# A change to a kernel

A Trainium2 kernel in raw Bass. Each change is traced through the code before it is run; then its result is given, and at the end why.

## The inputs

From the reference program:

~~~python
D_MODEL = 1024
BATCH = 1
SEQ = 1024
DEPTH = 1
DEC_BATCH = 8
DEC_SEQ = 1
PAST_LEN = 8192
PAGE_SIZE = 128
D_ATTN = D_MODEL // 2
D_CONV = D_MODEL // 2
N_HEADS = 8
HEAD_DIM = D_ATTN // N_HEADS
N_KV_HEADS = N_HEADS
N_IDX_HEADS = 8
IDX_DIM = 64
TOPK_MAX = 256
CONV_W = 31
N_BUCKETS = 32
MAX_DISTANCE = 128
Q_BLOCK = 128
EPS = 1e-6
D_IN_PROJ = 2 * D_ATTN + 2 * N_KV_HEADS * HEAD_DIM + N_IDX_HEADS * IDX_DIM + IDX_DIM + N_IDX_HEADS + 3 * D_CONV
kernel_name = "hymba_dsa_conformer_decode_step"
_drawn_inputs = setup_inputs
def setup_inputs(seed: int = 0) -> dict:
    key = jax.random.key(seed)
    ks = jax.random.split(key, 20)
    n_pages = PAST_LEN // PAGE_SIZE
    n_phys = (DEC_BATCH * n_pages * 5) // 4
    nrm = jax.random.normal
    f32 = jnp.float32
    x_prompt = nrm(ks[0], (BATCH, SEQ, D_MODEL), f32)
    x_sample = nrm(ks[1], (DEC_BATCH, DEC_SEQ, D_MODEL), f32)
    cache_k = nrm(ks[2], (DEPTH, n_phys, PAGE_SIZE, N_KV_HEADS, HEAD_DIM), f32)
    cache_v = nrm(ks[3], (DEPTH, n_phys, PAGE_SIZE, N_KV_HEADS, HEAD_DIM), f32)
    cache_k_idx = nrm(ks[4], (DEPTH, n_phys, PAGE_SIZE, IDX_DIM), f32)
    state_conv = 0.5 * nrm(ks[5], (DEPTH, DEC_BATCH, CONV_W - 1, D_CONV), f32)
    page_table = jax.random.permutation(ks[6], n_phys)[:DEC_BATCH * n_pages].reshape(DEC_BATCH, n_pages).astype(jnp.int32)
    rel_bias = 0.5 * nrm(ks[7], (N_BUCKETS, N_HEADS), f32)
    norm_g = 1.0 + 0.05 * nrm(ks[8], (DEPTH, D_MODEL), f32)
    w_in = nrm(ks[9], (DEPTH, D_MODEL, D_IN_PROJ), f32) * (D_MODEL ** -0.5)
    q_norm_g = 1.0 + 0.05 * nrm(ks[10], (DEPTH, HEAD_DIM), f32)
    k_norm_g = 1.0 + 0.05 * nrm(ks[11], (DEPTH, HEAD_DIM), f32)
    dw_w = nrm(ks[12], (DEPTH, CONV_W, D_CONV), f32) * (CONV_W ** -0.5)
    dw_b = 0.02 * nrm(ks[13], (DEPTH, D_CONV), f32)
    ln_g = 1.0 + 0.05 * nrm(ks[14], (DEPTH, D_CONV), f32)
    ln_b = 0.02 * nrm(ks[15], (DEPTH, D_CONV), f32)
    w_out = nrm(ks[16], (DEPTH, D_ATTN + D_CONV, D_MODEL), f32) * ((D_ATTN + D_CONV) ** -0.5)
    return {'x_prompt': x_prompt, 'x_sample': x_sample, 'cache_k': cache_k, 'cache_v': cache_v,
            'cache_k_idx': cache_k_idx, 'state_conv': state_conv, 'page_table': page_table,
            'rel_bias': rel_bias, 'norm_g': norm_g, 'w_in': w_in, 'q_norm_g': q_norm_g,
            'k_norm_g': k_norm_g, 'dw_w': dw_w, 'dw_b': dw_b, 'ln_g': ln_g, 'ln_b': ln_b,
            'w_out': w_out}
def setup_inputs(seed=0):
    import zlib
    import numpy as np
    out = dict(_drawn_inputs(seed))
    spreads = {}
    factors = {'rel_bias': 3.054, 'q_norm_g': 8.0, 'dw_b': 5.588, 'ln_g': 3.714, 'ln_b': 8.0}
    for name, (base, spread) in spreads.items():
        noise = np.random.default_rng([zlib.crc32(name.encode()), seed]).standard_normal(out[name].shape)
        drawn = base * np.exp(spread * noise) if base else spread * noise
        out[name] = jnp.asarray(drawn.astype(out[name].dtype))
    for name, factor in factors.items():
        out[name] = (out[name] * factor).astype(out[name].dtype)
    return out
~~~

## The kernel

This version passes the check below. Parts that the changes do not touch are left out, as marked.

~~~python
import concourse.bass as bass
from concourse import mybir
F32 = mybir.dt.float32
BF16 = mybir.dt.bfloat16
U16 = mybir.dt.uint16
U32 = mybir.dt.uint32
I32 = mybir.dt.int32
ALU = mybir.AluOpType
ACT = mybir.ActivationFunctionType
AXX = mybir.AxisListType.X
P = 128
D = 1024
KC = D // P
SEQ = 1024
NT = SEQ // P
NB = 8
ROWS = SEQ + NB
H = 8
# ... lines 19 to 21 left out
PAST = 8192
PAGE = 128
NPAGE = PAST // PAGE
SEGS = 16
SEG = PAST // SEGS
CW = 31
# ... lines 28 to 37 left out
def bucket_edges():
# ... lines 39 to 43 left out
    b = np.where(n < 16, n, np.minimum(large, NBK - 1))
    return b, [int(np.argmax(b >= m)) for m in range(NBK)]
def constants():
# ... lines 47 to 50 left out
    parts["mean"] = np.full((P, P), 1.0 / DA)
# ... lines 52 to 54 left out
    parts["segbase"] = ((p % SEGS) * SEG)[:, None]
# ... lines 56 to 99 left out
        before = [(self.ds[u], self.n[u]) for u in self.units if self.n[u] and self.units[u] & self.units[unit]]
# ... lines 101 to 103 left out
    def full(self, tag):
        u, n = self.at[tag]
        return self.fs[u], n
# ... lines 107 to 113 left out
def build(nc, offs, x_prompt, x_sample, cache_k, cache_v, cache_ki, state_conv, page_table, rel_bias, norm_g,
# ... lines 115 to 120 left out
    def region(nbytes):
        o = at[0]
        at[0] += (nbytes + 31) // 32 * 32
        return o
# ... lines 125 to 129 left out
    def sb(name, shape, dt, off=None):
        return nc.alloc_sbuf_tensor_at(name, shape, dt, offset=region(nbytes(shape, dt)) if off is None else off)
    rXT = region(KC * ROWS * 4)
    rW = region(2 * KC * 512 * 4)
    rQK = region(2 * 4 * SEQ * 4)
    rV = region(NT * 512 * 4)
    rQI = region(4 * SEQ * 4)
    rGC = region(4 * SEQ * 4)
    rU = region(4 * (CW - 1 + SEQ) * 4)
    rSC = region(4480 * 4)
    rKI = region(SEQ * 4)
    rTP = region(H * BAND * 4)
    rKV = region(8256)
# ... lines 143 to 168 left out
    stN = sb("stN", [120, 2, 512], F32, rGC + 8192)
# ... lines 170 to 175 left out
    conv = uT[:, :, CW - 1:CW - 1 + SEQ]
# ... lines 177 to 187 left out
    junk = sb("junk", [P, SEQ], BF16, rKV + 4096)
    srow = sb("srow", [NB, 512], F32, rKV + 6176)
    KVr = sb("KVr", [P, 3, 512], F32, rKV)
    dE = sb("dE", [P, SEG + 1], F32, rQK)
    dC = sb("dC", [P, SEG + 1], F32, rQK + 2080)
    dM = sb("dM", [P, SEG + 1], F32, rQK + 4160)
    OH = sb("OH", [P, 2, TOPK], F32, rQK + 6240)
    OA = sb("OA", [P, TOPK], F32, rQK + 8288)
    iota = sb("iota", [P, TOPK], F32, rQK + 9312)
    rbB = sb("rbB", [P, NBK, H], F32, rQK + 10336)
    ge = sb("ge", [P, 16, NBK + 1], F32, rQK)
    ohb = sb("ohb", [P, 16, NBK], F32, rQK + 2144)
    pv3 = sb("pv3", [P, 16, NBK], F32, rQK + 11360)
    Pm = sb("Pm", [P, 3, 1024], F32, rXT)
    PTs = sb("PTs", [P, 4, 1024], F32, rXT + 12288)
    prod = sb("prod", [P, 512], F32, rXT + 28672)
    stP = sb("stP", [P, 240], F32, rXT + 30720)
    Pn = sb("Pn", [P, 2, NB, 32], F32, rXT + 28672)
    LG = sb("LG", [P, 2, NB, H], F32, rXT + 31680)
    kat = [rKI]
    def sk(name, shape, dt):
        o = kat[0]
        kat[0] += (nbytes(shape, dt) + 31) // 32 * 32
        assert kat[0] <= rKI + SEQ * 4
        return sb(name, shape, dt, o)
    rQZ = region(4 * P * 4)
    qz = sb("qz", [P, 2, 2, P], F32, rQZ)
    resid = [sb("resid0", [P, 512], F32, rQZ), sb("resid1", [P, 512], F32, rKV + 6144)]
    zq = sb("zq", [NB, 512], F32, rQZ)
    vrow = sb("vrow", [P, 512], F32, rSC + 12800)
    vslot = [KVr[:, 0, :], KVr[:, 1, :], KVr[:, 2, :], vrow[:, :]]
    mcum = sb("mcum", [P, SEQ], U16, rQZ)
    SD = sb("SD", [P, SEG + 1], F32)
    NC = offs["selnew"][0]
    Cc = sb("Cc", [P, NC], F32)
    def const(k, rows=P):
        a, n = offs[k]
        return Cc[0:rows, a:a + n]
    ident = const("ident")
    rb = sb("rb", [NBK, H], F32)
    rb0 = sb("rb0", [NB, H], F32)
    gqB = sb("gqB", [P, 2, HD], F32)
    ss = sb("ss", [P, 16], F32)
    rst = sb("rst", [P, 16], F32)
    rtm = sb("rtm", [P, 16], F32)
    nss = sb("nss", [P, 8], F32)
    nrs = sb("nrs", [P, 8], F32)
    ntm = sb("ntm", [P, 8], F32)
    wI = sb("wI", [P, NT, 8], F32)
    sT = sb("sT", [P, 4, 4, NB], F32)
    sx = sb("sx", [P, 4, NB], F32)
    wS = sb("wS", [NB, 8], F32)
    sn = sb("sn", [NB, 16], F32)
    ptN = sb("ptN", [P, 4], I32)
    pageI = sb("pageI", [P, 4], I32)
    pageF = sb("pageF", [P, 4], F32)
    pidx = sb("pidx", [P, 8, 4], U32)
    PTf = sb("PTf", [P, 5], F32)
    chw = sb("chw", [P, 4, CW + 3], F32)
    thr = sb("thr", [P, 8], U32)
    cand = sb("cand", [P, 8], U32)
# ... lines 249 to 267 left out
    cS = sk("cS", [P, 4, NB], F32)
    cSq = sk("cSq", [P, 4, NB], F32)
    rS = sk("rS", [P, 2, NB], F32)
    sums = sk("sums", [P, NT * H], F32)
    mn = sk("mn", [P, 4], F32)
# ... lines 273 to 283 left out
    plan = PsumPlan(nc, units)
# ... lines 285 to 339 left out
    st_in = sem("st_in")
    made = {n: sem(n) for n in (
        "equals_counted", "chosen_counted", "rank_selectors", "cache_rows", "own_key_flags", "key_bias", "decode_u", "decode_conv", "own_logit",
        "logits", "logit_max", "logits_exp", "probs", "probs_cleared", "own_value", "row_masked", "row_scales", "keys_used")}
# ... lines 344 to 347 left out
    at_ready = sem("at_ready")
    row_sums = sem("row_sums")
    lnc = sem("ln_centered")
    lnq = sem("ln_squared")
    lnn = sem("ln_normed")
    lna = sem("ln_act")
    mixc_done = sem("mixc_done")
    x_again = [sem(f"x_again{i}") for i in range(2)]
    y_out = [sem(f"y_out{i}") for i in range(2)]
    NORMED = [("k", t) for t in range(NT + 1)] + [("q", t) for t in list(range(NT - 1, -1, -1)) + [NT]]
    ROW_GROUPS = ["qi", "v"]
    THIRD = ROWS // 3
    PIECES = 12
    QI_PIECES = [2, 5, 8, 11, 0, 1, 3, 4, 6, 7, 9, 10]
    def piece_rows(m):
        a = m % 3 * THIRD
        return a, min(THIRD, SEQ - a)
    RANKED = [(b, tl) for tl in range(2) for par in range(2) for b in range(par, NB, 2)]
    STEPS = [(i, h) for i in range(NT - 1, -1, -1) for h in range(H)]
    INDEX_STEPS = [(i, h) for i in range(2, NT) for h in range(H)]
    DURING_SEARCH = [("v", m) for m in range(9)] + [("ga", m) for m in range(PIECES)] + [("gc", m) for m in range(PIECES)]
    BITS = 31
    ACT_BLOCKS = (7, 6, 4, 2)
    DVE_BLOCKS = (5, 3)
# ... lines 372 to 378 stand in the diff
    Y_ADD = [Y_FROM + (8 * u + 7) // Y_RATE + 1 for u in range(YEARLY)]
    def cached_before(n):
        return min(8, (n + 1) // 5)
    def evacuated_after(r):
        return min(len(DURING_SEARCH), (r + 1) * 33 // 32)
    def zn_stored(n):
        return 16 * sum(1 for j in range(n % 2, n + 1, 2) if NORMED[j][0] == "k")
    block = nc.Block()
    block.__enter__()
    @block.tensor
    def _(pe):
        seen = {}
        def wait(s, v):
            if seen.get(s.name, 0) < v:
                seen[s.name] = v
                pe.wait_ge(s, v)
        def begin(tag, unit):
            for s, v in plan.take(tag, unit):
                wait(s, v)
            return pt(tag)
        def mm(out, lhsT, rhs, start=True, stop=True):
            return nc.tensor.matmul(out, lhsT, rhs, start=start, stop=stop)
        def tr(out, in_, n=P):
            return nc.tensor.transpose(out, in_, ident[0:n, 0:n])
        wait(const_in, 16)
        for t in range(NT):
            wait(x_normed, t + 1)
            for half in range(2):
                o = begin(("xt", t, half), f"b{(2 * t + half) % 4}")
# ... lines 408 to 411 left out
        o = begin(("xt", NT, 0), "b4")
# ... lines 413 to 416 left out
        o = begin("chw", "b5")
# ... lines 418 to 421 left out
        def natural(g, t):
# ... lines 423 to 427 left out
            rows = P if t < NT else NB
            o = begin(("z", g, t), f"b{ring[0] % 4}")
            ring[0] += 1
            for k in range(KC):
                last = mm(o[0:rows, 0:n], xT[:, k, t * P:t * P + rows], W[:, gi % 2, k, 0:n], k == 0, k == KC - 1)
            last.then_inc(plan.fill_sem(("z", g, t)), 1)
        def transposed(g, m):
# ... lines 435 to 437 left out
            o = begin(("zt", g, m), f"b{ring[0] % 4}")
# ... lines 439 to 442 left out
        def back_to_rows(g):
            for m in range(2, PIECES, 3):
                wait(*plan.drained(("zt", g, m)))
            o = begin(("z", g, NT), f"b{ring[0] % 4}")
# ... lines 447 to 450 left out
        def ki_transpose(t):
            wait(*plan.drained(("z", "kw", t)))
            o = begin(("kt", t), f"b{4 + t % 2}")
# ... lines 454 to 460 left out
        o = begin("tp", "b4")
        mm(o[0:H, 0:FW], rb[0:NBK, 0:H], oneh[:, :]).then_inc(plan.fill_sem("tp"), 1)
        def last_rows(c):
            wait(u_done, 3 * c + 3)
            o = begin("cp", "b6") if c == 0 else pt("cp")
# ... lines 466 to 473 left out
        def index_operands():
            wait(srow_done, 1)
            o = begin("Qb", "b4")
# ... lines 477 to 484 left out
            o = begin("Wb", "b5")
            mm(o[:, 0:16], wrep[:].rearrange("b a h -> b (a h)"), const("selpb", NB)).then_inc(plan.fill_sem("Wb"), 1)
        def own_score():
            wait(snew_ready, 1)
            o = begin("sn", "b6")
            mm(o[:, 0:1], selnew[:, :], sn[:, 8:9]).then_inc(plan.fill_sem("sn"), 1)
        for j, m in enumerate(QI_PIECES):
# ... lines 492 to 496 left out
            if j == 5:
                wait(made["decode_u"], 1)
                o = begin("urow", "b7")
# ... lines 500 to 506 left out
        def weigh(n):
            wait(drelu_done, n + 1)
            wait(*plan.drained("Wb"))
            o = begin(("dw", n), "b7")
            mm(o[0:16, :], Wb[:, n // 2].rearrange("p a b -> p (a b)"), drelu[:, n % 2, :]).then_inc(plan.fill_sem(("dw", n)), 1)
        def cached(n):
            wait(qb_ready, 1)
            o = begin(("ds", n), f"b{4 + n % 2}")
# ... lines 515 to 529 left out
        for n, (i, h) in enumerate(INDEX_STEPS):
            wait(qz_ready, n + 1)
            begin(("ix", i, h), ("SA", "SB")[n % 2])
# ... lines 533 to 547 left out
        def equal_before():
            wait(made["equals_counted"], 1)
            o = begin("eqoff", "b6")
            mm(o[:, 0:1], const("strict"), dC[:, SEG:SEG + 1]).then_inc(plan.fill_sem("eqoff"), 1)
        def chosen_before():
            wait(made["chosen_counted"], 1)
            o = begin("off", "b7")
            mm(o[:, 0:1], const("strict"), dC[:, SEG:SEG + 1]).then_inc(plan.fill_sem("off"), 1)
        def rank_row(s):
# ... lines 557 to 559 left out
            o = begin(("gr", s), f"b{6 + s % 2}")
            mm(o[:, :], OH[r:r + 32, b % 2, tl * P:(tl + 1) * P], dM[r:r + 32, 0:SEG]).then_inc(plan.fill_sem(("gr", s)), 1)
        def rank_pages(q):
            o = begin(("pages", q), f"b{6 + q % 2}")
# ... lines 564 to 568 left out
        def norm_transpose(n):
# ... lines 570 to 573 left out
            o = begin(("tr", g, t), f"b{4 + n % 2}")
# ... lines 575 to 577 left out
        def mean_of(tag, c_ap, n, unit, stat):
            o = begin((stat, tag), unit)
            for c in range(4):
                last = mm(o[:, 0:n], const("mean"), c_ap[:, c], c == 0, c == 3)
            last.then_inc(plan.fill_sem((stat, tag)), 1)
        def sl(half):
            return slice(half * 512, (half + 1) * 512)
        def row_variances(half):
            wait(lnq, half + 1)
            o = begin(("vc", half), f"b{6 + half}")
            for j in range(4):
                for c in range(4):
                    last = mm(o[:, j:j + 1], lnsq[:, c, j * P:(j + 1) * P], const("mean")[:, 0:1], c == 0, c == 3)
            last.then_inc(plan.fill_sem(("vc", half)), 1)
        def spread_rows(half):
            wait(made["row_scales"], 1)
            o = begin(("rs", half), f"b{6 + half}")
# ... lines 595 to 598 left out
        for n, (g, t) in enumerate(NORMED):
# ... lines 600 to 612 left out
            if n == 11:
                wait(taps_done, NTAP)
                mean_of(0, conv[:, :, sl(0)], 512, "b6", "mn")
                mean_of(1, conv[:, :, sl(1)], 512, "b7", "mn")
# ... lines 617 to 624 left out
        def t_unit():
            tcount[0] += 1
            return f"b{4 + tcount[0] % 2}"
        def scores(p):
            i, h = STEPS[2 * p]
# ... lines 630 to 634 left out
            for e in range(2):
                begin(("S", 2 * p + e), units_[e])
# ... lines 637 to 644 left out
        def probs_transpose(n, grp):
            i, h = STEPS[n]
            wait(exp_done, n + 1)
            o = begin(("pt", n, grp), t_unit())
            for kb in range(grp, min(grp + 4, i + 1)):
                last = tr(o[:, (kb - grp) * P:(kb - grp + 1) * P], Pm[:, n % 3, kb * P:(kb + 1) * P])
            last.then_inc(plan.fill_sem(("pt", n, grp)), 1)
        def values(p):
            i, h = STEPS[2 * p]
            if h == 0:
                begin(("o", i), "b6")
            o = pt(("o", i))[:, h // 2 * P:(h // 2 + 1) * P]
            for kb in range(i + 1):
                for e in range(2):
                    n = 2 * p + e
                    if kb % 4 == 0:
                        wait(*plan.drained(("pt", n, kb)))
                    last = mm(o[64 * e:64 * e + 64, :], V[:, kb, (h + e) * HD:(h + e + 1) * HD], PTs[:, n % 4, kb * P:(kb + 1) * P],
                              kb == 0, kb == i)
            if h == H - 2:
                last.then_inc(plan.fill_sem(("o", i)), 1)
            else:
                last.then_inc(pv_done, 1)
        def spread_sums(j):
            wait(row_sums, j + 1)
            o = begin(("rr", NT - 1 - j), t_unit())
            for h in range(H):
                r = 64 * (h % 2)
                last = mm(o[r:r + 64, h // 2 * P:(h // 2 + 1) * P], rs8[:, h:h + 1].broadcast_to([P, HD]), ident)
# ... lines 674 to 718 stand in the diff
                q = V_AT.index(n)
                half, tl = q // 2, q % 2
                if tl == 0:
                    wait(*plan.drained("pT"))
                    begin(("pv", half), "b7")
                o = pt(("pv", half))
                for g in range(4):
                    wait(vv_in[g], 16 * (q + 1))
# ... lines 727 to 733 stand in the diff
                for c in range(4):
                    for half in range(2):
                        last = mm(o[:, c * NB + 4 * half:c * NB + 4 * half + 4], zsr[:, 2, c * P:(c + 1) * P],
                                  ident[0:NB, 4 * half:4 * half + 4], True, False)
                        last = mm(o[:, c * NB + 4 * half:c * NB + 4 * half + 4], mk[:, half, c * P:(c + 1) * P],
                                  const("quad"), False, True)
                last.then_inc(plan.fill_sem("mixa"), 1)
        wo = W[:].rearrange("p a k n -> p (a k n)").rearrange("p (k n) -> p k n", n=D)
        def project(u, k, unit):
            t, half = Y[u]
            rows = P if t < NT else NB
            if k == 0:
                wait(wout_in, 16)
                wait(mixc_done, 3 if t == NT else 2)
                wait(*(plan.drained("mixa") if t == NT else (at_ready, NT - t)))
                begin(("y", u), unit)
            if t == NT:
                m = mixS[:, k, :]
            elif k < 4:
                m = qT[:, k, t * P:(t + 1) * P]
            else:
                m = conv[:, k - 4, t * P:(t + 1) * P]
            last = mm(pt(("y", u))[0:rows, :], m, wo[:, k, sl(half)], k == 0, k == KC - 1)
            if k == KC - 1:
                last.then_inc(plan.fill_sem(("y", u)), 1)
        PAIRS = len(STEPS) // 2
# ... lines 760 to 765 stand in the diff
                        probs_transpose(n, grp)
            if p >= 2:
                values(p - 2)
            for n in (2 * p, 2 * p + 1):
                decode_piece(n)
                for q in range(Y_RATE * (n - Y_FROM), Y_RATE * (n - Y_FROM + 1)):
                    if 0 <= q < KC * YEARLY:
                        project(q // KC, q % KC, f"b{1 + 2 * (q // KC % 2)}")
            if p % 4 == 1 and p > 4:
                spread_sums(p // 4 - 1)
        for u in range(YEARLY, len(Y)):
            for k in range(KC):
                project(u, k, f"b{u % 4}")
    @block.scalar
    def _(act):
        def copy(out, in_, tag, scale=1.0, func=ACT.Copy):
            act.wait_ge(*plan.full(tag))
            nc.scalar.activation(out, in_, func, scale=scale).then_inc(plan.drain_sem(tag), 1)
        def x_out(t):
            for half in range(2):
                copy(xT[:, 4 * half:4 * half + 4, t * P:(t + 1) * P], pt(("xt", t, half)).rearrange("p (k n) -> p k n", k=4), ("xt", t, half))
        act.wait_ge(cleared, 1)
        for t in range(NT + 1):
            act.wait_ge(x_in[t], 16)
            src = xn[:, t, :] if t < NT else xs[:, :]
# ... lines 791 to 840 left out
        for j, m in enumerate(QI_PIECES):
# ... lines 842 to 879 left out
        for n, (i, h) in enumerate(INDEX_STEPS):
# ... lines 881 to 907 left out
        for r in range(BITS + 1):
            act.wait_ge(cand_ready, r + 1)
            for j, i in enumerate(ACT_BLOCKS):
# ... lines 911 to 931 left out
        def squares(n, c_ap, sq_ap):
# ... lines 933 to 935 left out
            last.then_inc(lnq, 1)
# ... lines 937 to 941 left out
        def half_of(n):
            return conv[:, :, n * 512:(n + 1) * 512]
        for n, (g, t) in enumerate(NORMED):
# ... lines 945 to 951 left out
            if n >= 3:
                norm_out(n - 3)
            if n == 10:
                squares(0, half_of(0), lnsq)
            if n == 13:
                act.wait_ge(*plan.full(("vc", 0)))
                squares(1, half_of(1), lnsq)
        for n in range(len(NORMED) - 3, len(NORMED)):
            norm_out(n)
        def exps(n):
            i, h = STEPS[n]
            L = (i + 1) * P
            act.wait_ge(*plan.drained(("S", n)))
            nc.scalar.activation(Pm[:, n % 3, 0:L], Pm[:, n % 3, 0:L], ACT.Exp, bias=mn[:, n % 4:n % 4 + 1], scale=-1.0,
                                 accum_out=sums[:, n:n + 1]).then_inc(exp_done, 1)
        def probs_out(n):
            i, h = STEPS[n]
            for grp in range(0, i + 1, 4):
                w = min(4, i + 1 - grp) * P
                if n >= 4:
                    p = n // 2 - 2
                    if p % 4 == 3:
                        act.wait_ge(*plan.full(("o", STEPS[2 * p][0])))
                    else:
# ... lines 976 to 992 stand in the diff
            if n >= 2:
                probs_out(n - 2)
            if n < len(STEPS):
                exps(n)
            if 2 <= n < 4:
                silus(n - 2, half_of(n - 2))
            decode_piece(n)
    @block.vector
    def _(v):
        steps = [0]
        vec = nc.vector
        def link(ins):
            steps[0] += 1
            ins.then_inc(chain_s, 1)
            v.wait_ge(chain_s, steps[0])
        def rsqrt(y, a, t):
            link(vec.tensor_scalar(y.bitcast(U32), a.bitcast(U32), 1, None, ALU.logical_shift_right))
            link(vec.tensor_scalar(y.bitcast(I32), y.bitcast(I32), -1.0, float(0x5f3759df), ALU.mult, ALU.add))
            for _ in range(3):
                link(vec.scalar_tensor_tensor(t, a, -0.5, y, ALU.mult, ALU.mult))
                link(vec.tensor_tensor(t, t, y, ALU.mult))
                link(vec.scalar_tensor_tensor(y, t, 1.5, y, ALU.add, ALU.mult))
        vec.memset(ss[:], 1.0).then_inc(cleared, 1)
        link(vec.memset(Qb[:].rearrange("p a b c d -> p (a b c d)"), 0.0))
        for j, i in enumerate(ACT_BLOCKS):
# ... lines 1018 to 1044 left out
        def taps(lo, hi):
            for m in range(lo, hi):
# ... lines 1047 to 1057 left out
                else:
# ... lines 1059 to 1064 left out
                    ins = vec.scalar_tensor_tensor(conv[:, c, :] if j == CW - 1 else acc_, src, chw[:, c, j:j + 1], acc_, ALU.mult, ALU.add)
# ... lines 1066 to 1094 left out
        vec.tensor_tensor(SD[:, SEG:SEG + 1], pt("sn")[:, 0:1], const("negcol"), ALU.add).then_inc(plan.drain_sem("sn"), 1)
        taps(NTAP - 12, NTAP)
        done = 0
        for n, (i, h) in enumerate(INDEX_STEPS):
# ... lines 1099 to 1109 left out
        rows = [sc(i) for i in ACT_BLOCKS + DVE_BLOCKS] + [SD[:, :]]
# ... lines 1111 to 1115 left out
        def count(op, against, first):
            for j in range(first, 7):
                s = rows[j]
# ... lines 1119 to 1166 left out
        def mask(j):
            s = rows[j]
# ... lines 1169 to 1178 left out
        link(vec.tensor_scalar(dE[:], SD[:], th(6), None, ALU.is_equal))
        vec.tensor_tensor_scan(dC[:], dE[:], dE[:], 0.0, ALU.add, ALU.max).then_inc(made["equals_counted"], 1)
        def chosen():
# ... lines 1182 to 1185 left out
            link(vec.scalar_tensor_tensor(dM[:], SD[:], th(6), dE[:], ALU.is_gt, ALU.add))
            vec.tensor_tensor_scan(dC[:], dM[:], dM[:], 0.0, ALU.add, ALU.max).then_inc(made["chosen_counted"], 1)
        pos = ix[:, 0, :]
        def ranks():
# ... lines 1190 to 1195 left out
            link(vec.scalar_tensor_tensor(OA[:], iota[:], dM[:, SEG:SEG + 1], OA[:], ALU.is_lt, ALU.mult))
# ... lines 1197 to 1211 left out
        def addresses():
# ... lines 1213 to 1215 left out
            link(vec.tensor_scalar(col, pos, float(SEG - 1), None, ALU.min))
# ... lines 1217 to 1227 left out
            link(vec.tensor_scalar(isnew, pos, float(SEG), None, ALU.is_ge))
# ... lines 1229 to 1239 left out
        def norm(n):
# ... lines 1241 to 1258 left out
            dst = zq[:, :].rearrange("p (h d) -> p h d", h=H) if (g, t) == ("q", NT) else o
            vec.tensor_tensor(dst, o, gain, ALU.mult).then_inc(zn_ready, 1)
        def center(n, tag, c_ap, w):
            v.wait_ge(*plan.full(("mn", tag)))
            m = pt(("mn", tag))[:, 0:w].unsqueeze(1).broadcast_to([P, 4, w])
            vec.tensor_tensor(c_ap, c_ap, m, ALU.subtract).then_inc(plan.drain_sem(("mn", tag)), 1)
            v.wait_ge(*plan.drained(("mn", tag)))
            vec.memset(dsc[:, 5:6], 0.0).then_inc(lnc, 1)
        def spread(tag, c_ap, w, r, t):
            v.wait_ge(*plan.full(("vr", tag)))
            vp = pt(("vr", tag))[:, 0:w]
            link(vec.tensor_scalar(vp, vp, EPS, None, ALU.add))
            rsqrt(r, vp, t)
            vec.tensor_tensor(c_ap, c_ap, r.unsqueeze(1).broadcast_to([P, 4, w]), ALU.mult).then_inc(plan.drain_sem(("vr", tag)), 1)
            v.wait_ge(*plan.drained(("vr", tag)))
            vec.memset(dsc[:, 6:7], 0.0).then_inc(lnn, 1)
        def gate(n, c_ap, g_ap, out):
# ... lines 1276 to 1279 left out
        for n in range(len(NORMED)):
# ... lines 1281 to 1291 left out
                pages(2 * (n - 6))
                pages(2 * (n - 6) + 1)
            if n == 7:
                addresses()
            if n == 8:
                for h in range(H):
                    key_bias(h)
            if n == 9:
                center(0, 0, half_of(conv, 0), 512)
                center(1, 1, half_of(conv, 1), 512)
            if n == 14:
                for half in range(2):
                    tag = ("vc", half)
                    v.wait_ge(*plan.full(tag))
                    vec.tensor_scalar(ss[:, 4 * half:4 * half + 4], pt(tag)[:, 0:4], EPS, None, ALU.add).then_inc(plan.drain_sem(tag), 1)
                    v.wait_ge(*plan.drained(tag))
                rsqrt(rst[:, 0:8], ss[:, 0:8], rtm[:, 0:8])
                vec.memset(dsc[:, 4:5], 0.0).then_inc(made["row_scales"], 1)
        def decode_piece(n):
            if n == 11:
                v.wait_ge(zs_in, 16 * 2)
                v.wait_ge(zn_ready, len(NORMED))
                link(vec.memset(s64[:], 0.0))
                link(vec.tensor_tensor(zsr[:, 3, :], zq[:, :], zsr[:, 1, :], ALU.mult))
# ... lines 1316 to 1325 stand in the diff
                    link(vec.reduce_sum(cS[:, c, :], sp, AXX))
                    link(vec.scalar_tensor_tensor(cS[:, c, :], sT[:, 1, c, :], chw[:, c, CW - 1:CW], cS[:, c, :], ALU.mult, ALU.add))
# ... lines 1328 to 1343 stand in the diff
                vec.tensor_tensor(prod[:], KVr[:, r % 3, :], pt(("qb", b)), ALU.mult).then_inc(made["keys_used"], 1)
                v.wait_ge(made["keys_used"], r + 1)
                last = vec.reduce_sum(LG[:, tl, b, :], prod[:].rearrange("p (h d) -> p h d", h=H), AXX)
                if tl == 1:
                    last.then_inc(plan.drain_sem(("qb", b)), 1)
# ... lines 1349 to 1369 stand in the diff
                link(vec.tensor_scalar(s64[:, 7:8], s64[:, 0:1], -1.0, 1.0, ALU.mult, ALU.add))
                link(vec.tensor_tensor(own, own, s64[:, 7:8], ALU.mult))
# ... lines 1372 to 1385 stand in the diff
                vr = zsr[:, 2, :].rearrange("p (h d) -> p h d", h=H)
                vec.tensor_tensor(vr, vr, pn8[:, 8:16].unsqueeze(2).broadcast_to([NB, H, HD]), ALU.mult).then_inc(made["own_value"], 1)
            if n in (V_AT[1] + 1, V_AT[3] + 1):
                half = n // V_AT[3]
                v.wait_ge(*plan.drained(("st", 1)))
                v.wait_ge(*plan.full(("pv", half)))
                vec.tensor_tensor(mk[:, half, :].rearrange("p (h d) -> p h d", h=H), pt(("pv", half)).rearrange("p (h d) -> p h d", h=H),
# ... lines 1393 to 1399 stand in the diff
        def invert_sums(j):
            v.wait_ge(exp_done, (j + 1) * H)
            vec.reciprocal(rs8[:], sums[:, j * H:(j + 1) * H]).then_inc(row_sums, 1)
        def attn_out(j):
            i = NT - 1 - j
            g = gaT[:, :, i * P:(i + 1) * P]
            v.wait_ge(*plan.full(("rr", i)))
            vec.tensor_tensor(g, g, pt(("rr", i)).rearrange("p (c n) -> p c n", c=4), ALU.mult).then_inc(plan.drain_sem(("rr", i)), 1)
            v.wait_ge(*plan.full(("o", i)))
            v.wait_ge(*plan.drained(("rr", i)))
            vec.tensor_tensor(qT[:, :, i * P:(i + 1) * P], g, pt(("o", i)).rearrange("p (c n) -> p c n", c=4), ALU.mult).then_inc(plan.drain_sem(("o", i)), 1)
            v.wait_ge(*plan.drained(("o", i)))
            vec.memset(dsc[:, 3:4], 0.0).then_inc(at_ready, 1)
        def scale_rows(half):
            c_ap = half_of(conv, half)
            v.wait_ge(*plan.full(("rs", half)))
            vec.tensor_tensor(c_ap, c_ap, pt(("rs", half)).unsqueeze(1).broadcast_to([P, 4, 512]), ALU.mult) \
                .then_inc(plan.drain_sem(("rs", half)), 1)
            v.wait_ge(*plan.drained(("rs", half)))
            vec.memset(dsc[:, 6:7], 0.0).then_inc(lnn, 1)
        def residual(u):
            t, half = Y[u]
            r = P if t < NT else NB
            v.wait_ge(x_again[u % 2], 16 * (u // 2 + 1))
            v.wait_ge(*plan.full(("y", u)))
            vec.tensor_tensor(resid[u % 2][0:r, :], resid[u % 2][0:r, :], pt(("y", u))[0:r, :], ALU.add).then_inc(plan.drain_sem(("y", u)), 1)
        for m in range(PIECES - 4, PIECES):
            v.wait_ge(*plan.drained(("zt", "gc", m)))
# ... lines 1428 to 1434 stand in the diff
            if h == 2 and n >= H:
                invert_sums(n // H - 1)
            if h == 4 and n >= H:
                attn_out(n // H - 1)
            v.wait_ge(*plan.full(("S", n)))
            s = pair_of(("S", n), L)
            link(vec.tensor_tensor(s[:, L - bw:L], s[:, L - bw:L], TP[:, h, BAND - bw:BAND], ALU.subtract))
            if n >= 3:
                i3 = STEPS[n - 3][0]
# ... lines 1444 to 1449 stand in the diff
                half = (n - 4) // 2
                gate(half, half_of(conv, half), half_of(gcT, half), half_of(conv, half))
# ... lines 1452 to 1457 stand in the diff
            residual(u)
    @block.gpsimd
    def _(g):
        pool = nc.gpsimd
        pool.memset(qz[:].rearrange("p a b n -> p (a b n)"), 0.0).then_inc(pool_step, 1)
        pool.memset(uT[:, :, 0:CW - 1], 0.0).then_inc(uzero_done, 1)
        g.wait_ge(pidx_ready, 1)
        pages_ap = cache_ki.rearrange("a n (c k) d -> (a n c) (k d)", c=8)
        def load_cached(n):
            for ch in range(4 * n, 4 * n + 4):
                if n == 0:
                    for t in range(NT):
                        for half in range(2):
                            g.wait_ge(*plan.full(("xt", t, half)))
                else:
                    g.wait_ge(ct_ready, ch - 3)
                pool.indirect_dma_start(out=cin[:, ch % 4, :], out_offset=None, in_=pages_ap,
                                        in_offset=bass.IndirectOffsetOnAxis(ap=pidx[:, ch % 8, ch // 8:ch // 8 + 1], axis=0),
                                        bounds_check=NPHYS * 8 - 1, oob_is_err=False).then_inc(cin_in[ch % 4], 16)
        def loaded(n):
            for k in range(4):
                g.wait_ge(cin_in[k], 16 * n)
        load_cached(0)
        load_cached(1)
# ... lines 1482 to 1526 left out
    def _(sp):
# ... lines 1528 to 1543 left out
        for j, src in enumerate((dw_w[0], dw_b, ln_g, ln_b)):
# ... lines 1545 to 1583 left out
        sp.dma_start(SD[:, 0:SEG], scd.rearrange("(p n) -> p n", n=SEG)).then_inc(sd_in, 16)
# ... lines 1585 to 1596 left out
        for n, (g, t) in enumerate(NORMED):
            if g == "k":
                sp.wait_ge(zn_ready, n + 1)
                src = zN[0:P if t < NT else NB, n % 2, :]
                if t < NT:
                    dst = k_p[0, 0, t * P:(t + 1) * P].rearrange("t h d -> t (h d)")
                else:
                    dst = k_s[0, :, 0].rearrange("b h d -> b (h d)")
                sp.dma_start(dst, src).then_inc(zn_out[n % 2], 16)
        sp.wait_ge(*plan.full(("z", "q", NT)))
        sp.dma_start(W[:].rearrange("p a k n -> p (a k n)").rearrange("p (k n) -> p k n", n=D), w_out[0].rearrange("(k p) n -> p k n", p=P)).then_inc(wout_in, 16)
        keep(conv_s[0, :, 0:CW - 2, :], state_conv[0, :, 1:CW - 1, :])
        sp.wait_ge(zn_out[0], zn_stored(16))
        sp.wait_ge(zn_out[1], zn_stored(17))
        sp.wait_ge(mixc_done, 2)
        sp.wait_ge(srow_out, 16)
        sp.dma_start(zsr[:, 1, :], k_s[0, :, 0].rearrange("b h d -> b (h d)")).then_inc(zs_in, 16)
        sp.dma_start(zsr[:, 2, :], v_s[0, :, 0].rearrange("b h d -> b (h d)")).then_inc(zs_in, 16)
        for half in range(2):
            sp.dma_start(stN[:, half, :], state_conv[0, 4 * half:4 * half + 4].rearrange("b w c -> (b w) c")).then_inc(st_in, 16)
        sp.wait_ge(at_ready, 2)
        def load_again(u):
            t, half = Y[u]
            cs = slice(half * 512, (half + 1) * 512)
            if t == NT:
                sp.dma_start(resid[u % 2][0:NB, :], x_sample[:, 0, cs]).then_inc(x_again[u % 2], 16)
            else:
                sp.dma_start(resid[u % 2][:, :], x_prompt[0, t * P:(t + 1) * P, cs]).then_inc(x_again[u % 2], 16)
        sp.wait_ge(*plan.full(("qb", 7)))
        sp.wait_ge(made["own_logit"], 1)
        load_again(0)
        load_again(1)
        for u, (t, half) in enumerate(Y):
            cs = slice(half * 512, (half + 1) * 512)
            sp.wait_ge(*plan.drained(("y", u)))
            r = P if t < NT else NB
            dst = y_p[0, t * P:(t + 1) * P, cs] if t < NT else y_s[:, 0, cs]
            sp.dma_start(dst, resid[u % 2][0:r, :]).then_inc(y_out[u % 2], 16)
            if u + 2 < len(Y):
                sp.wait_ge(y_out[u % 2], 16 * (u // 2 + 1))
                load_again(u + 2)
        for k in range(2):
            sp.wait_ge(y_out[k], 16 * (len(Y) // 2))
        sp.wait_ge(store, 16 * nstore[0])
    block.__exit__(None, None, None)
INS = ["x_prompt", "x_sample", "cache_k", "cache_v", "cache_k_idx", "state_conv", "page_table", "rel_bias", "norm_g", "w_in",
       "q_norm_g", "k_norm_g", "dw_w", "dw_b", "ln_g", "ln_b", "w_out"]
OUTS = [(1, SEQ, D), (NB, 1, D), (1, 1, SEQ, H, HD), (1, 1, SEQ, H, HD), (1, 1, SEQ, HD), (1, 1, CW - 1, 512),
        (1, NB, 1, H, HD), (1, NB, 1, H, HD), (1, NB, 1, HD), (1, NB, CW - 1, 512)]
def kernel(**inputs):
    import numpy as np
    import concourse.bacc as bacc
    from concourse.bass_utils import run_bass_kernel_spmd
    nc = bacc.Bacc("TRN2", target_bir_lowering=False, num_devices=1)
    arrays, args = {}, []
    for name in INS:
        a = np.ascontiguousarray(inputs[name])
        arrays[f"in_{name}"] = a
# ... lines 1655 to 1658 left out
    for i, shape in enumerate(OUTS):
# ... lines 1660 to 1663 left out
~~~

## The check

Each version is built for the chip and then run in the instruction-level simulator with its race detector on. The run must end, and the outputs must be finite and agree with the reference within bounds. A version can fail by a data race, a semaphore race, a deadlock, NaN or inf, wrong values, a read of memory that it has not written, or a refusal by the build. The simulator fills memory that was never written with NaN and refuses most reads of bytes that still belong to an earlier tile.

## Change 1, to the kernel above

~~~diff
--- before.py
+++ after.py
@@ -372,7 +372,11 @@
     NA = len(ACT_BLOCKS)
     DVE_CHUNKS = [0, 1, 2, 3]
     NTAP = len(DVE_CHUNKS) * CW
-    V_AT = [37, 41, 45, 49]
+    K_FROM = 2
+    AT = {"state": 16, "conv": 19, "mean": 21, "squares": 22, "variance": 25, "spread": 25, "silu": 26, "gate": 28,
+          "own_flag": 28, "own_logit": 32, "logits": 33, "rows": 34, "exp": 36, "probs": 37, "columns": 38, "own_prob": 39,
+          "own_value": 40, "mix": 57}
+    V_AT = [42, 46, 50, 54]
     Y = [(t, half) for t in list(range(NT - 1, 0, -1)) + [NT, 0] for half in range(2)]
     YEARLY = 8
     Y_FROM, Y_RATE = 34, 2
@@ -674,45 +678,47 @@
             last.then_inc(plan.fill_sem(("rr", NT - 1 - j)), 1)
         def small_transposes(tag, src, sem_v, n_in, width):
             wait(*sem_v)
-            o = begin(tag, "b7")
+            o = begin(tag, t_unit())
             for c in range(4):
                 last = tr(o[:, c * width:(c + 1) * width], src[:, c * P:(c + 1) * P], n_in)
             last.then_inc(plan.fill_sem(tag), 1)
-        def decode_piece(n):
-            if n in (18, 19):
-                small_transposes(("st", n - 18), stN[:, n - 18, :], (st_in, 32), 120, 120)
-            if n == 23:
-                wait(made["decode_conv"], 1)
-                mean_of("s", cS, NB, "b7", "mn")
-            if n == 25:
-                wait(lnq, 3)
-                mean_of("s", cSq, NB, "b7", "vr")
-            if 2 <= n < 18 and n % 2 == 0:
-                b = n // 2 - 1
+        def query_rows(n):
+            r = (n - K_FROM) // 2
+            if 0 <= r < 16 and r % 2 == 0:
+                b = r // 2
                 wait(zn_ready, len(NORMED))
                 o = begin(("qb", b), "b7")
                 mm(o[:, :], ident[0:NB, b:b + 1].broadcast_to([NB, P]), zq[:, :]).then_inc(plan.fill_sem(("qb", b)), 1)
-            if n == 27:
+        def decode_piece(n):
+            if 0 <= n - AT["state"] < 2:
+                small_transposes(("st", n - AT["state"]), stN[:, n - AT["state"], :], (st_in, 32), 120, 120)
+            if n == AT["mean"]:
+                wait(made["decode_conv"], 1)
+                mean_of("s", cS, NB, "b7", "mn")
+            if n == AT["variance"]:
+                wait(lnq, 3)
+                mean_of("s", cSq, NB, "b7", "vr")
+            if n == AT["own_flag"]:
                 wait(made["own_key_flags"], 1)
                 o = begin("isn", "b7")
                 mm(o[0:64, 0:1], isn8[:].rearrange("p a h -> p (a h)"), const("e127")).then_inc(plan.fill_sem("isn"), 1)
-            if n == 28:
+            if n == AT["own_logit"]:
                 wait(made["own_logit"], 1)
                 o = begin("ln", "b7")
                 mm(o[0:64, 0:8], const("s64", NB), pn8[:, 0:8]).then_inc(plan.fill_sem("ln"), 1)
-            if n == 30:
+            if n == AT["rows"]:
                 wait(made["logits"], 1)
                 o = begin("lt", "b7")
                 for tl in range(2):
                     last = tr(o[0:64, tl * P:(tl + 1) * P], LG[:, tl].rearrange("p b h -> p (b h)"))
                 last.then_inc(plan.fill_sem("lt"), 1)
-            if n == 34:
+            if n == AT["columns"]:
                 wait(made["probs"], 1)
                 o = begin("pT", "b7")
                 for tl in range(2):
                     last = tr(o[:, tl * 64:(tl + 1) * 64], LT[:, tl * P:(tl + 1) * P], 64)
                 last.then_inc(plan.fill_sem("pT"), 1)
-            if n == 35:
+            if n == AT["own_prob"]:
                 o = begin("pn", "b7")
                 mm(o[0:NB, 0:8], const("s64t", 64), s64[:, 8:16]).then_inc(plan.fill_sem("pn"), 1)
             if n in V_AT:
@@ -727,7 +733,7 @@
                 for g in range(4):
                     last = mm(o[32 * g:32 * g + 32, :], Pn[:, tl, 4 * half + g, :], vslot[g], tl == 0, tl == 1)
                 last.then_inc(plan.fill_sem(("pv", half)) if tl == 1 else v_used, 1)
-            if n == 52:
+            if n == AT["mix"]:
                 wait(made["own_value"], 1)
                 wait(made["row_masked"], 2)
                 o = begin("mixa", "b7")
@@ -760,6 +766,7 @@
         for p in range(PAIRS + 2):
             if p < PAIRS:
                 scores(p)
+                query_rows(2 * p)
             if 1 <= p <= PAIRS:
                 for n in (2 * p - 2, 2 * p - 1):
                     for grp in range(0, STEPS[n][0] + 1, 4):
@@ -976,17 +983,17 @@
                         act.wait_ge(pv_done, p - p // 4 + 1)
                 copy(PTs[:, n % 4, grp * P:grp * P + w], pt(("pt", n, grp))[:, 0:w], ("pt", n, grp))
         def decode_piece(n):
-            if n in (19, 20):
-                half = n - 19
+            half = n - 1 - AT["state"]
+            if 0 <= half < 2:
                 copy(stT[:, :, half * 120:(half + 1) * 120], pt(("st", half))[:, 0:480].rearrange("p (c r) -> p c r", c=4), ("st", half))
-            if n == 24:
+            if n == AT["squares"]:
                 squares(2, cS, cSq)
-            if n == 27:
+            if n == AT["silu"]:
                 silus(2, cS)
-            if n == 32:
+            if n == AT["exp"]:
                 act.wait_ge(made["logit_max"], 1)
                 nc.scalar.activation(LT[:, :], LT[:, :], ACT.Exp, bias=s64[:, 3:4], accum_out=s64[:, 4:5]).then_inc(made["logits_exp"], 1)
-            if n == 35:
+            if n == AT["columns"] + 1:
                 act.wait_ge(made["probs_cleared"], 1)
                 copy(Pn[:, :, :, 0:H], pt("pT")[:, 0:P].rearrange("p (t b h) -> p t b h", t=2, b=NB), "pT")
         for n in range(len(STEPS) + 2):
@@ -1316,10 +1323,10 @@
                 v.wait_ge(own_bias_in, 16)
                 link(vec.reduce_sum(pn8[:, 0:8], zsr[:, 3, :].rearrange("p (h d) -> p h d", h=H), AXX))
                 vec.scalar_tensor_tensor(pn8[:, 0:8], pn8[:, 0:8], HD ** -0.5, rb0[:, :], ALU.mult, ALU.add).then_inc(made["own_logit"], 1)
-            if n in (21, 22):
+            if 0 <= n - AT["conv"] < 2:
                 for half in range(2):
                     v.wait_ge(*plan.drained(("st", half)))
-                for c in (0, 1) if n == 21 else (2, 3):
+                for c in (0, 1) if n == AT["conv"] else (2, 3):
                     sp = stP[:].rearrange("p (b w) -> p b w", b=NB)
                     link(vec.tensor_tensor(sp, stT[:, c, :].rearrange("p (b w) -> p b w", b=NB),
                                            chw[:, c, 0:CW - 1].unsqueeze(1).broadcast_to([P, NB, CW - 1]), ALU.mult))
@@ -1328,16 +1335,16 @@
                     last = vec.tensor_scalar(cS[:, c, :], cS[:, c, :], chw[:, c, CW:CW + 1], None, ALU.add)
                     if c < 3:
                         link(last)
-                if n == 22:
+                if n == AT["conv"] + 1:
                     last.then_inc(made["decode_conv"], 1)
-            if n == 23:
+            if n == AT["mean"]:
                 center(2, "s", cS[:], NB)
-            if n == 26:
+            if n == AT["spread"]:
                 spread("s", cS[:], NB, rS[:, 0, :], rS[:, 1, :])
-            if n == 28:
+            if n == AT["gate"]:
                 gate(2, cS[:], sT[:, 3], mixS[:, 4:8, :])
-            if 2 <= n < 18:
-                r = n - 2
+            if n % 2 == 0 and 0 <= n - K_FROM < 32:
+                r = (n - K_FROM) // 2
                 b, tl = r // 2, r % 2
                 v.wait_ge(*plan.full(("qb", b)))
                 v.wait_ge(kv_in[r % 3], 16 * (r // 3 + 1))
@@ -1349,21 +1356,22 @@
                     v.wait_ge(*plan.drained(("qb", b)))
                 else:
                     link(last)
-            if n == 18:
+            if n == AT["gate"] + 1:
                 vec.memset(Pn[:].rearrange("p t b h -> p (t b h)"), 0.0).then_inc(made["probs_cleared"], 1)
-            if n == 27:
+            if n == AT["logits"]:
                 vec.scalar_tensor_tensor(LG[:].rearrange("p t b h -> p (t b h)"), LG[:].rearrange("p t b h -> p (t b h)"), HD ** -0.5,
                                          LB[:].rearrange("p t b h -> p (t b h)"), ALU.mult, ALU.add).then_inc(made["logits"], 1)
+            if n == AT["own_flag"] + 1:
                 v.wait_ge(*plan.full("isn"))
                 vec.tensor_copy(s64[:, 0:1], pt("isn")[0:64, 0:1]).then_inc(plan.drain_sem("isn"), 1)
-            if n == 28:
+            if n == AT["own_logit"]:
                 v.wait_ge(*plan.full("ln"))
                 v.wait_ge(*plan.drained("isn"))
                 vec.tensor_tensor(s64[:, 16:24], pt("ln")[0:64, 0:8], const("i64h", 64), ALU.mult).then_inc(plan.drain_sem("ln"), 1)
                 v.wait_ge(*plan.drained("ln"))
                 link(vec.reduce_sum(s64[:, 1:2], s64[:, 16:24], AXX))
             own = LT[:, TOPK - 1:TOPK]
-            if n == 30:
+            if n == AT["rows"]:
                 v.wait_ge(*plan.full("lt"))
                 vec.tensor_copy(LT[:, :], pt("lt")[0:64, 0:TOPK]).then_inc(plan.drain_sem("lt"), 1)
                 v.wait_ge(*plan.drained("lt"))
@@ -1372,14 +1380,14 @@
                 link(vec.scalar_tensor_tensor(own, s64[:, 1:2], s64[:, 0:1], own, ALU.mult, ALU.add))
                 link(vec.reduce_max(s64[:, 2:3], LT[:, :], AXX))
                 vec.tensor_scalar(s64[:, 3:4], s64[:, 2:3], -1.0, None, ALU.mult).then_inc(made["logit_max"], 1)
-            if n == 33:
+            if n == AT["probs"]:
                 v.wait_ge(made["logits_exp"], 1)
                 link(vec.reciprocal(s64[:, 5:6], s64[:, 4:5]))
                 link(vec.tensor_scalar(LT[:, :], LT[:, :], s64[:, 5:6], None, ALU.mult))
                 link(vec.tensor_tensor(s64[:, 6:7], own, s64[:, 0:1], ALU.mult))
                 link(vec.tensor_tensor(own, own, s64[:, 6:7], ALU.subtract))
                 vec.tensor_scalar(s64[:, 8:16], const("i64h", 64), s64[:, 6:7], None, ALU.mult).then_inc(made["probs"], 1)
-            if n == 36:
+            if n == AT["own_value"]:
                 v.wait_ge(*plan.full("pn"))
                 vec.tensor_copy(pn8[:, 8:16], pt("pn")[0:NB, 0:8]).then_inc(plan.drain_sem("pn"), 1)
                 v.wait_ge(*plan.drained("pn"))
@@ -1393,7 +1401,7 @@
                                   const("head").unsqueeze(2).broadcast_to([P, H, HD]), ALU.mult).then_inc(plan.drain_sem(("pv", half)), 1)
                 v.wait_ge(*plan.drained(("pv", half)))
                 vec.memset(dsc[:, 4:5], 0.0).then_inc(made["row_masked"], 1)
-            if n == 53:
+            if n == AT["mix"] + 1:
                 v.wait_ge(*plan.full("mixa"))
                 vec.tensor_tensor(mixS[:, 0:4, :].rearrange("p c b -> p (c b)"), pt("mixa")[:, 0:32], sT[:, 2].rearrange("p c b -> p (c b)"),
                                   ALU.mult).then_inc(plan.drain_sem("mixa"), 1)
@@ -1428,7 +1436,8 @@
         v.wait_ge(zn_out[0], zn_stored(16))
         v.wait_ge(zn_out[1], zn_stored(17))
         v.wait_ge(tp_in, 16)
-        for n, (i, h) in enumerate(STEPS):
+        def minimum(n):
+            i, h = STEPS[n]
             L = (i + 1) * P
             bw = min(BAND, L)
             m = sc(i) if i >= 2 else (cmask[:, P:2 * P] if i == 0 else cmask)
@@ -1444,6 +1453,7 @@
                 v.wait_ge(*plan.full(("pt", n - 3, i3 // 4 * 4)))
             vec.tensor_tensor_reduce(out=Pm[:, n % 3, 0:L], in0=s, in1=m, scale=1.0, scalar=3.0e38, op0=ALU.add, op1=ALU.min,
                                      accum_out=mn[:, n % 4:n % 4 + 1]).then_inc(plan.drain_sem(("S", n)), 1)
+        def pieces(n):
             if n < 2:
                 scale_rows(n)
             if n in (4, 6):
@@ -1452,6 +1462,11 @@
             decode_piece(n)
             if n in Y_ADD:
                 residual(Y_ADD.index(n))
+        for p in range(len(STEPS) // 2):
+            for n in (2 * p, 2 * p + 1):
+                minimum(n)
+            for n in (2 * p, 2 * p + 1):
+                pieces(n)
         invert_sums(NT - 1)
         attn_out(NT - 1)
         for u in range(sum(1 for a in Y_ADD if a < len(STEPS)), len(Y)):
~~~

### Trace

1. Hunks, in order.
 - Constants: `K_FROM = 2`, a table `AT`, and `V_AT` moved to [42, 46, 50, 54].
 - PE `small_transposes`: the unit for the `st` tiles changes from `"b7"` to `t_unit()`, that is b4 or b5.
 - PE `query_rows(n)`: split out of `decode_piece`; it fills `("qb", b)` in b7, now every fourth step.
 - PE `decode_piece`: numbers replaced by `AT`. `st` goes from 18, 19 to 16, 17; `mix` from 52 to 57; the others also move.
 - PE loop: `query_rows(2 * p)` follows `scores(p)`.
 - ACT `decode_piece`: the `st` drains go from 19, 20 to 17, 18, and other pieces move.
 - DVE `decode_piece`: key products on even n from 2 to 32; the Pn memset goes from 18 to 29; `isn` is split from `logits`.
 - DVE loop: `minimum` for both steps of a pair, then `pieces` for both.

2. `query_rows`. At p=1, n=2 gives r=0, b=0; at p=3, n=6 gives r=2, b=1; at p=15, n=30 gives r=14, b=7; at p=16, n=32 gives r=15, which is odd and fills nothing. The DVE consumes r=(n-2)/2 at even n: r=0 at n=2, r=1 at n=4 (drains qb 0), and r=15 at n=32 (drains qb 7). Does PE at p=3 wait in b7 for a drain that needs PE later? qb 1 needs qb 0 drained in pieces(4), in the DVE's pair 2. Pair 2 needs only S 4 and 5, from PE's p=2. The question closes.

3. b7 between the query rows. `mn` "s" is taken at n=21, after qb 4 (n=18), which is drained at n=20 in DVE pair 10, p=10 on PE. PE's p=10 runs `scores(10)` (S 20, 21) and `query_rows(20)` with r=9, which fills nothing. Then decode_piece(21) takes b7 and waits for pieces(20), whose inputs are already issued. No cycle shows here.

4. The DVE order. `minimum(2p)` and `minimum(2p+1)` come before both pieces. `attn_out(0)` sits in minimum(12) and waits for `("rr", 7)` and `("o", 7)`. PE issues `spread_sums(0)` at p=5 (5 % 4 == 1, 5 > 4), waiting for `row_sums` 1 from minimum(10), and values(3) with h=6 also at p=5. Both precede p=6, so DVE pair 6 can pass.

5. The t_unit ring. `tcount[0] += 1` then `f"b{4 + tcount[0] % 2}"`, so consecutive calls alternate b4 and b5. `begin` does `for s, v in plan.take(tag, unit): wait(s, v)`, and the printed line of `take` gathers `(self.ds[u], self.n[u])` for every overlapping unit already used: it waits until every earlier tile in that bank has been drained. Callers are `probs_transpose`, `spread_sums` and now `small_transposes`.

6. PE at p=8. The order is scores(8), query_rows(16), probs_transpose of n=14 and 15, values(6), decode_piece(16), decode_piece(17). `n - AT["state"]` is 0 and 1, so `("st", 0)` takes bank X and `("st", 1)` takes the other bank, Y. Each first waits for the tile before it in its bank: (15,0) in X and (15,4) in Y, since i=6 at n=15 gives groups 0 and 4. ACT copies these in probs_out(15) at its iteration 17. That iteration follows exps(16), which needs S 16 from scores(8), already issued. So both `st` fills can go out, given `st_in`. No stop so far.

7. Between `st` 1 and the next transposes, does another call turn the ring? `spread_sums` needs p % 4 == 1, and p=8 gives 0. `project` uses b1 and b3; `query_rows(18)` (r=8, b=4) uses b7; `scores(9)` uses its own units, not t_unit. So the next two calls, at p=9, are probs_transpose(16,0) in X and, because i=5 at n=16 gives `range(0, 6, 4)` = 0, 4, probs_transpose(16,4) in Y.

8. What drains X and Y? In the ACT piece, `half = n - 1 - AT["state"]`: n=17 gives half 0 and n=18 gives half 1. The ACT loop per n is `probs_out(n - 2)`, `exps(n)`, perhaps `silus`, then `decode_piece(n)`. At n=17, exps(17) needs S 17, which is available, so `("st", 0)` is drained; probs_transpose(16,0) in X can be taken.

9. At n=18, ACT first runs probs_out(16): groups 0 and 4. `copy` begins with `act.wait_ge(*plan.full(tag))`, so group 4 waits for the fill of `("pt", 16, 4)`. On PE that tile's `begin` waits for bank Y's drain count, which includes `("st", 1)`. That drain is issued by ACT's decode_piece(18), behind probs_out(16) in the same stream. The Trainium skill says each engine has its own instruction stream and that ACT's queue is strict FIFO, so the later copy cannot pass the waiting one.

10. Can another increment satisfy the wait? The drain semaphore of Y rises once per drained tile; the count asked for covers every tile taken, so `st` 1's own increment is needed. Is the `seen` cache a way past? It skips only values already waited for, and this count is new. Under the old code the `st` tiles sat in b7, which probs_transpose never takes, so ACT could drain them one iteration later without harm. The cycle PE (16,4) → ACT st 1 copy → ACT (16,4) copy → PE (16,4) closes on every schedule.

11. Pn and prod. Both are at `rXT + 28672`, 2048 bytes each (2·8·32·4 and 512·4). The memset is at n=29 and the key products at n=30 and 32 write `prod` after it. Pn columns 8 to 31 would then hold products rather than zeros. Those columns feed output rows of `pv` that the `head` constant multiplies; its content is in left-out lines, so the effect on values is not settled. It lies after step 18 in any case.

12. Remaining places. `lt` is at n=34, after r=15 at n=32 and `logits` at n=33. `pT` is at 38 after `probs` at 37, and its ACT copy at 39. The first `V_AT` entry is 42, after that copy. These orders hold on the lines printed.

13. Weighing. The Pn overlap comes later in the run and may be masked. The ring cycle at step n=16/18 involves no timing: PE stops at probs_transpose(16,4), ACT at the copy of that same tile, and the DVE soon lacks scores. The forecast is a deadlock.

Verdict before the run: it deadlocks (chance of passing: 4 in 100).

### Result

The version deadlocked.

~~~text
DeadlockException: Deadlock detected!
simulate(): machine quiescent with 15 timeline(s) still parked — deadlock:
  Core 0: PE waits for ACT, ACT waits for PE.
  Core 0: PE is stuck at I-2156 (Matmult, kernel.py:406): psum_drained_b5 (Sem115) is 35 and must be >= 36. ACT I-4057 (Activation, kernel.py:790) would add 1, but ACT is stuck at it; 35 more instructions would add to it.
  Core 0: ACT is stuck at I-4057 (Activation, kernel.py:790): psum_full_b5 (Sem105) is 36 and must be >= 37. PE I-2157 (Matmult, kernel.py:406) would add 1, but comes 1 instruction after I-2156, where PE is stuck; 34 more instructions would add to it.
  Core 0: SP is stuck at I-7914 (EventSemaphore, just before kernel.py:16
~~~

## Trying a fix

Step 9: bank Y is b5; PE needs psum_drained_b5 36, reads 35; ACT needs psum_full_b5 37, reads 36. Repair must drain `("st", 1)` before `probs_out(16)`, keeping `t_unit()`. Separately, step 11: `AT["gate"] + 1` puts the Pn memset before the last products; it moves after them.

~~~diff
--- before.py
+++ after.py
@@ -984,7 +984,7 @@
                 copy(PTs[:, n % 4, grp * P:grp * P + w], pt(("pt", n, grp))[:, 0:w], ("pt", n, grp))
         def decode_piece(n):
-            half = n - 1 - AT["state"]
-            if 0 <= half < 2:
-                copy(stT[:, :, half * 120:(half + 1) * 120], pt(("st", half))[:, 0:480].rearrange("p (c r) -> p c r", c=4), ("st", half))
+            if n == AT["state"] + 1:
+                for half in range(2):
+                    copy(stT[:, :, half * 120:(half + 1) * 120], pt(("st", half))[:, 0:480].rearrange("p (c r) -> p c r", c=4), ("st", half))
             if n == AT["squares"]:
                 squares(2, cS, cSq)
@@ -1357,5 +1357,5 @@
                 else:
                     link(last)
-            if n == AT["gate"] + 1:
+            if n == AT["logits"]:
                 vec.memset(Pn[:].rearrange("p t b h -> p (t b h)"), 0.0).then_inc(made["probs_cleared"], 1)
             if n == AT["logits"]:
~~~

At ACT iteration 17, `probs_out(15)` frees both banks, PE's p=8 fills both `st` tiles, and both copies then precede `probs_out(16)`, so the cycle opens. Drain counts per bank stay the same. The memset at 33 follows the product at 32 and precedes ACT's Pn copy at 39. The b7 sequence traced to `mix` shows no cycle; the risk left is in loads and overlaps on left-out lines. Chance of passing: 83 in 100.

The patched version passed the check.

The run confirms that draining both `st` tiles at ACT's n=17 opens the cycle, and no second fault showed in the check; the patched version was not run on a chip. The patch cures the fault and keeps `t_unit()` and the table `AT`. It gives up only the one-step spread of the two `st` copies on ACT. The memset hunk was not tested alone, so the need for it is not proven.

## Why change 1 failed

The rule comes from the code and the message: a bank is refilled only after its earlier tile is drained, and an engine's copy waits for its tile's fill, so a drain must not stand behind a wait for the next tile in that bank. In the earlier kernel the `st` tiles sat in b7, which `probs_transpose` never takes. A chip would hang too: the Trainium skill gives each engine its own instruction stream and makes ACT strict FIFO.

The trace in hindsight. The forecast was right, and by the real cause: steps 7 to 10 hold.

Step 1 is false in "the others also move": `variance` stays at 25, as before.

Step 2 is false in "Pair 2 needs only S 4 and 5": `minimum(4)` and `minimum(5)` also wait for `("pt", 1, …)` and `("pt", 2, …)`, and `pieces(4)` for `qb` and `kv_in`. Those transposes are issued by p=2, so its closure stands.

Step 11 named a possible second fault, the Pn memset at 29 before the products at 30 and 32. The patched version clears at `AT["logits"]`, 33. No run showed the effect of the early memset on values, and the content of the `head` constant is left out. Step 5 rested partly on left-out lines of `take`.

Step 13 is false in "the DVE soon lacks scores": `scores(9)` had issued S 18 and 19 before PE stopped. The DVE stops in `minimum(19)`, which waits for the fill of `("pt", 16, 4)`, the tile that PE cannot begin. The forecast does not rest on this.

To carry over. When a PSUM tile moves into a bank ring that another producer shares, check that its drain on the evacuating engine comes before that engine's wait for the next tile in the same bank.
